# A change to a kernel

A Trainium2 kernel in raw Bass for eight cores. Each change is traced through the code before it is run; then its result is given, and at the end why.

## The inputs

From the reference program:

~~~python
D_MODEL = 1024
BATCH = 8
SEQ = 4096
DEPTH = 1
HEAD_DIM = 64
MIX_WIDTH = D_MODEL
ATT_WIDTH = MIX_WIDTH // 2
CONV_WIDTH = MIX_WIDTH - ATT_WIDTH
N_ATT_HEADS = ATT_WIDTH // HEAD_DIM
N_CONV_GROUPS = CONV_WIDTH // HEAD_DIM
N_GROUPS = N_ATT_HEADS + N_CONV_GROUPS
CONV_K = 3
D_FF = 256 * ((8 * D_MODEL // 3 + 255) // 256)
Q_BLOCK = 128
N_MOD = 9
EPS = 1e-6
IN_COLS = 3 * ATT_WIDTH + N_ATT_HEADS + 3 * CONV_WIDTH
def setup_inputs(seed: int = 0) -> dict:
    key = jax.random.key(seed)
    ks = jax.random.split(key, 20)
    f32 = jnp.float32
    D = D_MODEL
    def nrm(k, shape, fan_in):
        return jax.random.normal(k, shape, f32) * (fan_in ** -0.5)
    def gain(k, n):
        return 1.0 + 0.02 * jax.random.normal(k, (n,), f32)
    return {
        "x": jax.random.normal(ks[0], (BATCH, SEQ, D), f32),
        "c": jax.random.normal(ks[1], (BATCH, D), f32),
        "ada_w": nrm(ks[2], (D, N_MOD * D), D),
        "ada_b": 0.02 * jax.random.normal(ks[3], (N_MOD * D,), f32),
        "norm1_g": gain(ks[4], D),
        "ffn1_w_gate": nrm(ks[5], (D, D_FF), D),
        "ffn1_w_up": nrm(ks[6], (D, D_FF), D),
        "ffn1_w_down": nrm(ks[7], (D_FF, D), D_FF),
        "norm2_g": gain(ks[8], D),
        "w_in": nrm(ks[9], (D, IN_COLS), D),
        "forget_bias": 3.0 + 3.0 * jax.random.uniform(ks[10], (N_ATT_HEADS,), f32),
        "conv_w": nrm(ks[11], (CONV_K, CONV_WIDTH), CONV_K),
        "group_norm_g": gain(ks[12], MIX_WIDTH),
        "w_out": nrm(ks[13], (MIX_WIDTH, D), MIX_WIDTH),
        "norm3_g": gain(ks[14], D),
        "ffn2_w_gate": nrm(ks[15], (D, D_FF), D),
        "ffn2_w_up": nrm(ks[16], (D, D_FF), D),
        "ffn2_w_down": nrm(ks[17], (D_FF, D), D_FF),
        "final_g": gain(ks[18], D),
    }
~~~

## The kernel

This version passes the check below. Parts that the changes do not touch are left out, as marked.

~~~python
from contextlib import ExitStack
import numpy as np
import concourse.bass as bass
import concourse.mybir as mybir
from concourse.bass_utils import run_bass_kernel_spmd
F32 = mybir.dt.float32
BF16 = mybir.dt.bfloat16
AF = mybir.ActivationFunctionType
ALU = mybir.AluOpType
NB = 8
TB = 512
NFC = 22
EPS = 1e-6
NEG = -30000.0
FH = ((0, 12), (12, 10))
NSLOT = 5
NSLOT1 = 8
TAIL = 60
REST = 70
N_CONST = 19
IN_UNITS = [(0, 256), (256, 256), (512, 256), (768, 256), (1024, 256), (1280, 264),
            (1544, 256), (1800, 256), (2056, 256), (2312, 256), (2568, 256), (2824, 256)]
IN_ORDER = (4, 5, 0, 1, 2, 3, 8, 10, 6, 9, 11, 7)
class Eng:
    def __init__(self, e):
        self.e = e
        self.seen = {}
    def wait_ge(self, sem, n):
        if n > self.seen.get(id(sem), 0):
            self.e.wait_ge(sem, n)
            self.seen[id(sem)] = n
class Banks:
    def __init__(self, banks):
        self.banks = banks
        self.turn = {}
        self.until = {}
        self.bank = {}
        self.end = {}
    def next(self, ring):
        k = self.turn.get(ring, 0)
        self.turn[ring] = k + 1
        return ring[k % len(ring)]
    def take(self, name, b, sem, n):
        self.bank[name] = b
        before = self.until.get(b)
        self.until[b] = (sem, n)
        return before
    def close(self, name):
        self.end[name] = len(self.end) + 1
    def tile(self, name):
        return self.banks[self.bank[name]]
WIDE = (0, 1, 2, 3, 4, 5, 6, 7)
FRING = (6, 7)
EARLY = 4
FRING4 = (2, 6, 3, 7)
def build_program():
    nc = bass.Bass("TRN2", target_bir_lowering=False)
    def din(name, shape):
        return nc.dram_tensor(name, shape, F32, kind="ExternalInput")
# ... lines 60 to 72 left out
    out_d = nc.dram_tensor("outc", [NB, 128, 8 * TB], F32, kind="ExternalOutput")
    def dscr(name, shape, dt=BF16):
        return nc.dram_tensor(name, shape, dt, kind="Internal")
# ... lines 76 to 82 left out
    hm_d = dscr("hms", [NB, 128, 8 * TB])
    with ExitStack() as st:
        base = [nc.sbuf_base + (-nc.sbuf_base) % 64]
        def at(name, off, shape, dt):
            return nc.alloc_sbuf_tensor_at(name, shape, dt, offset=off)
        def room(nbytes):
            off = base[0]
            base[0] += nbytes + (-nbytes) % 32
            return off
        def sem(name):
            return st.enter_context(nc.semaphore(name))
# ... lines 94 to 96 left out
        KT = at("KT", o_arena, [128, 4, 8 * TB], BF16)
# ... lines 98 to 119 left out
        sl = [at(f"sl{k}", o_pt + 3072 + 1024 * k, [128, TB], BF16) for k in range(3)]
        csb = at("csb", o_pt, [128, TB], F32)
        y1 = [at(f"y1{k}", o_pt + 2048 + 2048 * k, [128, TB], F32) for k in range(2)]
        o_osb = room(4096)
        osb = [at(f"osb{k}", o_osb + 2048 * k, [128, TB], F32) for k in range(2)]
        o_sq = room(4096)
        sq = [at(f"sq{k}", (o_sq if k < 4 else o_osb) + 1024 * (k % 4), [128, TB], BF16) for k in range(8)]
        nt = [at(f"nt{k}", room(2048), [128, TB], F32) for k in range(2)]
        osq = [at(f"osq{k}", o_sq + 1024 * k, [128, TB], BF16) for k in range(2)]
        o_gsrc = room(8192)
        gsrc = [at(f"gsrc{k}", o_gsrc + 2048 * k, [128, TB], F32) for k in range(4)]
        ada_late = [at(f"ada_late{k}", o_gsrc + 4096 * k, [128, 1024], F32) for k in range(2)]
        rs = [at(f"rs{k}", room(2048), [128, TB], F32) for k in range(2)]
# ... lines 133 to 159 left out
        pbanks = [st.enter_context(nc.psum_tensor(f"pb{k}", [128, 512], F32)) for k in range(8)]
# ... lines 161 to 167 left out
        d_ada = [sem(f"d_ada{k}") for k in range(5)]
        d_adl = [sem(f"d_adl{k}") for k in range(2)]
        d_adg = [sem(f"d_adg{k}") for k in range(2)]
        d_x = [sem(f"d_x{k}") for k in range(2)]
        d_x1s = [sem(f"d_x1s{k}") for k in range(2)]
        d_x1l = [sem(f"d_x1l{k}") for k in range(2)]
        d_hms = [sem(f"d_hms{k}") for k in range(8)]
        d_hm7 = sem("d_hm7")
        d_hml = sem("d_hml")
        d_out = [sem(f"d_out{k}") for k in range(2)]
        pe_done = sem("pe_done")
        p_const, p_ones = sem("p_const"), sem("p_ones")
        a_scol, a_sq, a_ln, a_rs = sem("a_scol"), sem("a_sq"), sem("a_ln"), sem("a_rs")
        a_h1, a_h2, a_h3 = sem("a_h1"), sem("a_h2"), sem("a_h3")
        a_silu, a_th, a_csb, a_bsb, a_y1 = sem("a_silu"), sem("a_th"), sem("a_csb"), sem("a_bsb"), sem("a_y1")
        a_gsq, a_gln, a_grs, a_q, a_v = sem("a_gsq"), sem("a_gln"), sem("a_grs"), sem("a_q"), sem("a_v")
        a_gcs, a_gcl, a_gcr = sem("a_gcs"), sem("a_gcl"), sem("a_gcr")
# ... lines 185 to 189 left out
        v_yT, v_k, v_z, v_v, v_cum, v_g = sem("v_yT"), sem("v_k"), sem("v_z"), sem("v_v"), sem("v_cum"), sem("v_g")
        v_bias, v_po, v_out, v_f = sem("v_bias"), sem("v_po"), sem("v_out"), sem("v_f")
        G = Banks(pbanks)
# ... lines 193 to 198 left out
        def nkb_of(i):
            return 4 * i + 4
        def pair_steps(i):
            return [(pr, kb) for pr in range(4) for kb in range(nkb_of(i))]
        def step0(i):
            return sum(4 * nkb_of(j) for j in range(i))
        def norms_in_order():
            order = [("n1", 0), ("n1", 1), ("n1", 2)]
            for i in range(2, NB):
                order += [("n2", i - 1), ("n1", i + 1)]
            order.append(("n2", NB - 1))
            for i in range(1, NB):
                order.append(("n3", i - 1))
                if i < NB - 1:
                    order.append(("nf", i - 1))
            order += [("n3", NB - 1), ("nf", NB - 2), ("nf", NB - 1)]
            return order
        def ada_at(i, t):
            if i == 0:
                return range(32 + 16 * min(t, 11) // 11, 32 + 16 * min(t + 1, 11) // 11)
            if i == 1:
                return range(48 + 32 * t // NFC, 48 + 32 * (t + 1) // NFC)
            t += NFC * (i - 3)
            return range(80 + 64 * max(0, t) // 88, min(144, 80 + 64 * max(0, t + 1) // 88))
        def later(i, t, n):
            return (i + (t + n) // NFC, (t + n) % NFC)
        HALF_AT = {}
        LOAD_AT = {}
        for i_ in range(NB):
            for t_ in range(NFC):
                for k_ in ada_at(i_, t_):
                    if k_ % 8 == 7:
                        HALF_AT[later(i_, t_, 2 if i_ > 0 else 1)] = k_ // 8
                    if k_ % 2 == 1 and 24 <= k_ // 2 + 2 < 72:
                        LOAD_AT.setdefault(later(i_, t_, 1), []).append(k_ // 2 + 2)
        NORMS = norms_in_order()
        sq_before = {}
        for m, name in enumerate(NORMS):
            norm_no[name] = m
            sq_before[name] = 8 * m
        def tensor_program(e):
            pe = Eng(e)
            def open_group(name, sem, n, bank=None):
                before = G.take(name, G.next(WIDE) if bank is None else bank, sem, n)
                if before is not None:
                    pe.wait_ge(before[0], before[1])
                return G.tile(name)
            def close_group(mm, name):
                mm.then_inc(pe_done, 1)
                G.close(name)
            def unit(name):
                if name not in unit_no:
                    n = unit_no[name] = len(unit_no)
                    pe.wait_ge(d_ws[n % NSLOT], 16 * (n // NSLOT + 1))
                return wsl[unit_no[name] % NSLOT]
            def unit_used(name, group):
                unit_end[unit_no[name]] = G.end[group]
            def mod_half(n):
                v, hc = n // 2, n % 2
                pe.wait_ge(v_ada, 8 * n + 8)
                ps = open_group(("mod", v, hc), v_modc, n + 1)
                for f in range(4):
                    mm = e.matmul(ps[:, f:f + 1], mod_acc[n % 2][:, f * 128:(f + 1) * 128], ones_f[:, 0:1],
                                  start=True, stop=True)
                close_group(mm, ("mod", v, hc))
            def norm_stats(kind, i):
                m = norm_no[(kind, i)]
                ps = open_group((kind, i), a_ln, m + 1)
                for dc in range(8):
                    pe.wait_ge(a_sq, sq_before[(kind, i)] + dc + 1)
                    mm = e.matmul(ps[:], mean_b[:], sq[dc][:], start=(dc == 0), stop=(dc == 7))
                close_group(mm, (kind, i))
            def ffn1(i):
                for h, (f0, nf) in enumerate(FH):
                    for fc in range(f0, f0 + nf):
                        n = NFC * i + fc
                        for kind, W, sem in (("g1", W1g, a_silu), ("u1", W1u, v_act)):
                            if i == 0 and fc % 2 == 0:
                                pe.wait_ge(d_w1[fc + (kind == "u1")], 16)
                            ps = open_group((kind, i, fc), sem, n + 1)
                            for kc in range(8):
                                pe.wait_ge(a_h1, 8 * i + kc + 1)
                                mm = e.matmul(ps[:], W[:, fc, kc, :], hT[:, kc, :], start=(kc == 0), stop=(kc == 7))
                            close_group(mm, (kind, i, fc))
# ... lines 283 to 288 left out
                    for dc in range(8):
                        m = 16 * i + 8 * h + dc
                        ps = open_group(("d1", i, h, dc), v_dn1, m + 1)
                        if i == 0:
                            pe.wait_ge(d_wc1[dc], 16 * (h + 1))
                        else:
                            pe.wait_ge(d_ws1[dc], 16 * (2 * i + h - 1))
                        dv = wd1[m % NSLOT1][:, 0:nf * 128].rearrange("p (j d) -> p j d", j=nf)
                        for j in range(nf):
                            pe.wait_ge(v_act, NFC * i + f0 + j + 1)
                            mm = e.matmul(ps[:], dv[:, j, :], actT[:, j, :], start=(j == 0), stop=(j == nf - 1))
                        close_group(mm, ("d1", i, h, dc))
            def gn_conv(i, n):
                pe.wait_ge(a_gcs, 4 * i + n + 1)
                ps = open_group(("gc", i, n), a_gcl, 4 * i + n + 1, n % 2 if i <= EARLY else 2 * (n % 2))
                mm = e.matmul(ps[:], blk_b[:], sq[n % 2][:], start=True, stop=True)
                close_group(mm, ("gc", i, n))
            tile_no = [0]
            def in_proj(i):
                if i > 0:
                    pe.wait_ge(d_hml, 16 * i)
                v0v = unit(("in", i, 4))[:, 0:2048].rearrange("p (k f) -> p k f", k=8)
                v1v = unit(("in", i, 5))[:, 0:2112].rearrange("p (k f) -> p k f", k=8)
                for tt in range(4):
                    n = 4 * i + tt
                    for what, wv, nw, sem in (("v0", v0v, 256, a_v), ("v1", v1v, 264, v_v)):
                        ps = open_group((what, i, tt), sem, n + 1)
                        for kc in range(8):
                            if i == 0:
                                pe.wait_ge(a_h1, 8 * NB + kc + 1)
                            mm = e.matmul(ps[:, 0:nw], hT[:, kc, tt * 128:(tt + 1) * 128], wv[:, kc, :],
                                          start=(kc == 0), stop=(kc == 7))
# ... lines 321 to 323 left out
                for u in range(4):
# ... lines 325 to 339 left out
                    if u == 2:
                        pe.wait_ge(v_z, 3 * i + 3)
                        ps = open_group(("cum", i), v_cum, 2 * i + 2)
                        e.matmul(ps[:, 0:32], tri_f[:], sp_[:].rearrange("p a h -> p (a h)"), start=True, stop=True)
# ... lines 344 to 346 left out
                for cc in range(4):
                    for what, u0, sem in (("C", 8, a_csb), ("X", 10, v_u), ("B", 6, a_bsb)):
# ... lines 349 to 355 left out
                        unit_used(wname, (what, i, cc))
            def ffn2(i, rings):
                for h, (f0, nf) in enumerate(FH):
                    for j in range(nf):
                        fc = f0 + j
                        n = NFC * i + fc
                        for kind, sem in (("g2", v_sg), ("u2", v_act2)):
                            wname = (kind, i, fc // 2)
                            wv = unit(wname)[:, 0:2048].rearrange("p (k f) -> p k f", k=8)
                            ps = open_group((kind, i, fc), sem, n + 1, G.next(rings[-1]))
                            for kc in range(8):
                                pe.wait_ge(a_h3, 8 * i + kc + 1)
                                mm = e.matmul(ps[:], wv[:, kc, (fc % 2) * 128:(fc % 2 + 1) * 128], hF[:, kc, :],
                                              start=(kc == 0), stop=(kc == 7))
                                if kc == 7:
                                    close_group(mm, (kind, i, fc))
                                    unit_used(wname, (kind, i, fc))
                                yield (kind, i, fc) if kc == 7 else None
                    for dc in range(8):
                        wname = ("d2", i, h, dc)
                        dv = unit(wname)[:, 0:nf * 128].rearrange("p (j d) -> p j d", j=nf)
                        ps = open_group(("d2", i, h, dc), v_dn2, 16 * i + 8 * h + dc + 1, G.next(rings[-1]))
                        for j in range(nf):
                            pe.wait_ge(v_act2, NFC * i + f0 + j + 1)
                            mm = e.matmul(ps[:], dv[:, j, :], actT[:, j, :], start=(j == 0), stop=(j == nf - 1))
                            if j == nf - 1:
                                close_group(mm, ("d2", i, h, dc))
                                unit_used(wname, ("d2", i, h, dc))
                            yield ("d2", i, h, dc) if j == nf - 1 else None
            def attention(i):
                steps = pair_steps(i)
                nkb = nkb_of(i)
                rings = [FRING4 if i <= EARLY else FRING]
                fgen = ffn2(i - 1, rings) if i > 0 else iter(())
                done = [0]
                def fill(upto, key):
                    while done[0] < upto:
                        name = next(fgen)
                        done[0] += 1
                        if name is not None:
                            closed.setdefault(key, []).append(name)
                def qk(s):
                    pr, kb = steps[s]
                    dq = kb - 4 * i
                    n0 = max(0, dq) * 128
                    pe.wait_ge(a_q, 4 * i + pr + 1)
                    pe.wait_ge(v_k, 4 * (kb // 4) + pr + 1)
                    t = tile_no[0] % 2 if i > EARLY else 0
                    tile_no[0] += 1
                    both = []
                    for half in range(2):
                        ps = open_group(("s", i, s, half), a_p, 2 * (step0(i) + s) + half + 1, 2 * t + half)
                        both.append(ps)
                    for half in range(2):
                        b0 = 64 * half
                        mm = e.matmul(both[half][:, n0:TB], KT[b0:b0 + 64, pr, kb * 128:(kb + 1) * 128],
                                      qT[b0:b0 + 64, pr, n0:TB], start=True, stop=(dq < 0))
                        if dq < 0:
                            close_group(mm, ("s", i, s, half))
                    if dq >= 0:
                        for half in range(2):
                            mm = e.matmul(both[half][:, n0:n0 + 128], ident_b[:], mask_b[:], start=False, stop=True)
                            close_group(mm, ("s", i, s, half))
                def pv(s):
                    pr, kb = steps[s]
                    n0 = max(0, kb - 4 * i) * 128
                    for half in range(2):
                        k = 2 * (step0(i) + s) + half
                        if kb == 0:
                            open_group(("po", i, pr, half), v_po, 8 * i + 2 * pr + half + 1, 4 + half)
                        po = G.tile(("po", i, pr, half))
                        pe.wait_ge(a_v, 4 * i + 4)
                        pe.wait_ge(v_v, 4 * i + 4)
                        pe.wait_ge(p_ones, 1)
                        pe.wait_ge(a_p, k + 1)
                        c0 = 2 * half
                        mm = e.matmul(po[:, n0:TB], Vc[:, kb, pr, c0:c0 + 128], pt[(2 * s + half) % 6][:, n0:TB],
                                      start=(kb == 0), stop=(kb == nkb - 1))
                        if kb == nkb - 1:
                            close_group(mm, ("po", i, pr, half))
                def gn_att(pr):
                    pe.wait_ge(a_gsq, 8 * i + 2 * pr + 2)
                    t = tile_no[0] % 2 if i > EARLY else 0
                    tile_no[0] += 1
                    ps = open_group(("ga", i, pr), a_gln, 4 * i + pr + 1, 2 * t)
                    e.matmul(ps[:], wa_b[0:65, :], osq[0][0:65, :], start=True, stop=False)
                    mm = e.matmul(ps[:], wb_b[:], osq[1][:], start=False, stop=True)
                    close_group(mm, ("ga", i, pr))
                total = 528 - TAIL if i > 0 else 0
                if i == NB - 1:
                    total = 528 - TAIL - REST
                qk(0)
                for s in range(len(steps)):
                    if s + 1 < len(steps) and i > EARLY:
                        qk(s + 1)
                    fill(total * (2 * s + 1) // (2 * len(steps)), (i, s))
                    if s + 1 < len(steps) and i <= EARLY:
                        qk(s + 1)
                    pv(s)
                    fill(total * (2 * s + 2) // (2 * len(steps)), (i, s))
                    if s >= nkb and s % nkb == 2:
                        gn_att(s // nkb - 1)
                    if s == 3 or (s == 5 and i > 0):
# ... lines 459 to 466 left out
                gn_att(3)
                if i > 0:
                    fill(total + TAIL, (i, last))
                rings.append(WIDE)
                return fgen
            def out_proj(i):
                for dc in range(8):
                    wname = ("o", i, dc // 2)
                    wv = unit(wname)[:, 0:2048].rearrange("p (k f) -> p k f", k=8)
                    ps = open_group(("out", i, dc), v_out, 8 * i + dc + 1)
                    for n_, kc in enumerate((4, 5, 6, 7, 0, 1, 2, 3)):
                        pe.wait_ge(v_yT, 12 * i + (kc - 3 if kc >= 4 else 4 + 2 * kc + 2))
                        mm = e.matmul(ps[:], wv[:, kc, (dc % 2) * 128:(dc % 2 + 1) * 128], yT[:, kc, :],
                                      start=(n_ == 0), stop=(n_ == 7))
                    close_group(mm, ("out", i, dc))
                    unit_used(wname, ("out", i, dc))
                    if dc == 2 and 0 < i < NB - 1:
                        norm_stats("nf", i - 1)
            pe.wait_ge(p_const, N_CONST)
            norm_stats("n1", 0)
            for n in range(4):
                mod_half(n)
# ... lines 489 to 505 left out
        def scalar_program(e):
            act = Eng(e)
            def group(name):
                act.wait_ge(pe_done, G.end[name])
                return G.tile(name)
            def square(kind, i, dc):
                name = (kind, i)
                if kind == "n1":
                    act.wait_ge(d_x[i % 2], 16 * (i // 2 + 1))
                    if i >= 3:
                        act.wait_ge(d_hms[dc], 16 * (i - 2))
                elif kind == "n2":
                    act.wait_ge(v_dn1, 16 * i + 8 + dc + 1)
                elif kind == "n3":
                    act.wait_ge(pe_done, G.end[("ga", i, 3)])
                    act.wait_ge(v_out, 8 * i + dc + 1)
                else:
                    act.wait_ge(pe_done, G.end[("ga", min(i + 1, NB - 1), 3)])
                    act.wait_ge(v_yT, 12 * min(i + 2, NB))
                    act.wait_ge(v_dn2, 16 * i + 8 + dc + 1)
                m = norm_no[name]
                if m > 0:
                    act.wait_ge(pe_done, G.end[NORMS[m - 1]])
                e.activation(sq[dc][:], xb[i % 2][:, dc, :], AF.Square).then_inc(a_sq, 1)
            def rstd(kind, i):
                m = norm_no[(kind, i)]
# ... lines 532 to 546 left out
            def h1(i):
                if i > 0:
                    act.wait_ge(pe_done, G.end[("u1", i - 1, NFC - 1)])
                for dc in range(8):
                    act.wait_ge(v_nm1, 8 * i + dc + 1)
                    c0 = dc if i < NB else 24 + dc
                    e.activation(hT[:, dc, :], nt[dc % 2][:], AF.Identity, bias=modc[:, c0:c0 + 1],
                                 scale=1.0).then_inc(a_h1, 1)
            def h2(i, dc):
                n = 8 * (i - 1) + dc
                act.wait_ge(v_nm2, n + 1)
                if i < NB - 1:
                    dst = sq[dc][:]
                else:
                    dst = h7[:, dc, :]
                e.activation(dst, nt[dc % 2][:], AF.Identity, bias=modc[:, 24 + dc:25 + dc],
                             scale=1.0).then_inc(a_h2, 1)
            def store_h2(i, dc):
                n = 8 * (i - 1) + dc
                act.wait_ge(a_h2, n + 1)
                e.dma_start(out=hm_d[i][:, dc * TB:(dc + 1) * TB], in_=sq[dc][:]).then_inc(d_hms[dc], 16)
            def h3(i, dc):
                act.wait_ge(v_nm3, 8 * i + dc + 1)
                if i == 0 and dc == 0:
                    act.wait_ge(d_hm7, 16)
                e.activation(hF[:, dc, :], nt[dc % 2][:], AF.Identity, bias=modc[:, 48 + dc:49 + dc],
                             scale=1.0).then_inc(a_h3, 1)
            def load_rows(i, t):
                for p in LOAD_AT.get((i, t), ()):
                    act.wait_ge(v_ada, 2 * p - 2)
                    e.dma_start(out=ada_late[p % 2][:], in_=ada_d[p // 8, p // 4 % 2, p % 4]).then_inc(d_adg[p % 2], 16)
            def ffn1(i):
                for fc in range(NFC):
# ... lines 580 to 586 left out
                        square("n2", i - 1, 2 * fc - 1)
                    if i > 1 and fc == 6:
                        rstd("n2", i - 1)
                    if i > 1 and 7 <= fc <= 10:
                        h2(i - 1, 2 * fc - 14)
                        h2(i - 1, 2 * fc - 13)
                    if i > 1 and 8 <= fc <= 11:
                        store_h2(i - 1, 2 * fc - 16)
                        store_h2(i - 1, 2 * fc - 15)
                    if 16 <= fc <= 19:
                        square("n1", i + 1, 2 * fc - 32)
                        square("n1", i + 1, 2 * fc - 31)
                rstd("n1", i + 1)
                h1(i + 1)
            gcr = [nt[0], nt[1], rs[0], rs[1]]
            def gc_square(i, n):
                act.wait_ge(v_cv, 4 * i + n + 1)
                if n >= 2:
                    act.wait_ge(pe_done, G.end[("gc", i, n - 2)])
                e.activation(sq[n % 2][:], gsrc[n][:], AF.Square).then_inc(a_gcs, 1)
            def gc_rstd(i, n0):
                if i == 0:
                    act.wait_ge(v_nm1, 8 * NB + 8)
# ... lines 610 to 613 left out
                for n in range(n0, n0 + 2):
                    ps = group(("gc", i, n))
                    e.activation(gcr[n][:], ps[:], AF.Ln, bias=EPS, scale=1.0).then_inc(a_gcl, 1)
                for n in range(n0, n0 + 2):
                    act.wait_ge(a_gcl, 4 * i + n + 1)
                    e.activation(gcr[n][:], gcr[n][:], AF.Exp, scale=-0.5).then_inc(a_gcr, 1)
            def gn_ln(i, pr):
                k = 4 * i + pr
                ps = group(("ga", i, pr))
                act.wait_ge(v_yT, 12 * i + (4 + 2 * pr if pr > 0 else 0))
                e.activation(gnr[:], ps[:], AF.Ln, bias=0.0, scale=1.0).then_inc(a_gln, 1)
                act.wait_ge(a_gln, k + 1)
                e.activation(gnr[:], gnr[:], AF.Exp, scale=-0.5).then_inc(a_grs, 1)
            def in_proj(i):
                kind, j = ("n2", NB - 1) if i == 0 else ("n3", i - 1)
                def norm_h(dc):
                    if i == 0:
                        h2(j, dc)
                    else:
                        h3(j, dc)
# ... lines 634 to 653 left out
                for cc in range(4):
# ... lines 655 to 662 left out
                    ps = group(("B", i, cc))
                    act.wait_ge(v_yT, 12 * i)
                    e.copy(gsrc[cc][:], ps[:]).then_inc(a_bsb, 1)
                    act.wait_ge(v_u, m + 1)
                    e.activation(y1[cc % 2][:], ubuf[cc % 2][:, 2:TB + 2], AF.Identity,
                                 scale=vecs[:, 48 + cc:49 + cc]).then_inc(a_y1, 1)
            def tanh(name):
                _, i, fc = name
                n = NFC * i + fc
                ps = group(name)
                act.wait_ge(v_sg, n - 1)
                e.activation(th[n % 2][:], ps[:], AF.Tanh, scale=0.5).then_inc(a_th, 1)
            def tanhs(key):
                for name in closed.get(key, ()):
                    if name[0] == "g2":
                        tanh(name)
            def ga_square(i, pr):
                act.wait_ge(v_po, 8 * i + 2 * pr + 2)
                if pr > 0:
                    act.wait_ge(pe_done, G.end[("ga", i, pr - 1)])
                else:
                    act.wait_ge(pe_done, G.end[("gc", i, 3)])
                e.activation(osq[0][0:65, :], osb[0][0:65, :], AF.Square).then_inc(a_gsq, 1)
                e.activation(osq[1][:], osb[1][:], AF.Square).then_inc(a_gsq, 1)
            def attention(i):
                steps = pair_steps(i)
                nkb = nkb_of(i)
                act.wait_ge(v_bias, i + 1)
                for s, (pr, kb) in enumerate(steps):
                    n0 = max(0, kb - 4 * i) * 128
                    if s == 0:
                        act.wait_ge(v_u, 4 * i + 4)
                    elif s <= 2:
                        act.wait_ge(v_cv, 4 * i + 2 + s)
                    for half in range(2):
                        k = 2 * (step0(i) + s) + half
                        h = 2 * pr + half
                        ps = group(("s", i, s, half))
                        e.activation(pt[(2 * s + half) % 6][:, n0:TB], ps[:, n0:TB], AF.Exp, bias=biasT[:, kb, h:h + 1],
                                     scale=0.125).then_inc(a_p, 1)
                    if s == 2:
                        gc_square(i, 0)
                        gc_square(i, 1)
                    if s == 4:
                        gc_rstd(i, 0)
                        gc_square(i, 2)
                        gc_square(i, 3)
                    if s == (4 if i == 0 else 6):
                        gc_rstd(i, 2)
                    if s >= nkb and s % nkb == 1:
                        ga_square(i, s // nkb - 1)
                    if s >= nkb and s % nkb == 3:
                        gn_ln(i, s // nkb - 1)
                    if s > 0:
                        tanhs((i, s - 1))
                tanhs((i, len(steps) - 1))
                ga_square(i, 3)
                tanhs((i, len(steps)))
                gn_ln(i, 3)
            def out_proj(i):
                if 0 < i < NB - 1:
                    for dc in range(8):
                        square("nf", i - 1, dc)
                    rstd("nf", i - 1)
                for dc in range(8):
                    square("n3", i, dc)
# ... lines 729 to 754 left out
        def vector_program(e):
            dve = Eng(e)
            def group(name):
                dve.wait_ge(pe_done, G.end[name])
                return G.tile(name)
# ... lines 760 to 799 left out
            def mod_derive(l):
                e.scalar_tensor_tensor(acol[:, l * 8:(l + 1) * 8], modc[:, (3 * l + 1) * 8:(3 * l + 2) * 8], 1.0,
                                       vecs[:, l * 8:(l + 1) * 8], ALU.add, ALU.mult).then_inc(v_mods, 1)
            def mod_gate(l):
                e.tensor_scalar(gcol[:, l * 8:(l + 1) * 8], modc[:, (3 * l + 2) * 8:(3 * l + 3) * 8],
                                (0.5, 1.0, 0.25)[l], None, ALU.mult).then_inc(v_mods, 1)
# ... lines 806 to 818 left out
            def nt_free(kind, i):
                if kind == "n1":
                    dve.wait_ge(a_h1, 8 * i + 8)
                elif kind == "n2":
                    dve.wait_ge(a_h2, 8 * i)
                else:
                    dve.wait_ge(a_h3, 8 * i + 8)
            def ada_hook(i, t):
                for k in ada_at(i, t):
                    ada_row(k)
                if (i, t) in HALF_AT:
                    mod_half(HALF_AT[(i, t)])
# ... lines 831 to 863 left out
            def gc_scale(i, n):
                dve.wait_ge(a_gcr, 4 * i + n + 1)
                e.scalar_tensor_tensor(yT[:, 4 + n, :], gsrc[n][:], vecs[:, 36 + n:37 + n], gcr[n][:],
                                       ALU.mult, ALU.mult).then_inc(v_yT, 1)
            def final_scale(i, dc):
                dve.wait_ge(a_rs, norm_no[("nf", i)] + 1)
                e.scalar_tensor_tensor(xb[i % 2][:, dc, :], xb[i % 2][:, dc, :], vecs[:, 24 + dc:25 + dc],
                                       rs[1][:], ALU.mult, ALU.mult).then_inc(v_fx, 1)
# ... lines 872 to 945 left out
            def ffn2_part(key):
                for name in closed.get(key, ()):
                    i = name[1]
                    ps = group(name)
                    if name[0] == "g2":
                        n = NFC * i + name[2]
                        dve.wait_ge(a_th, n + 1)
                        e.scalar_tensor_tensor(sg2[n % 2][:], th[n % 2][:], 1.0, ps[:],
                                               ALU.add, ALU.mult).then_inc(v_sg, 1)
                    elif name[0] == "u2":
                        n = NFC * i + name[2]
                        f0 = 0 if name[2] < 12 else 12
                        dve.wait_ge(v_sg, n + 1)
                        if name[2] == 12:
                            dve.wait_ge(pe_done, G.end[("d2", i, 0, 7)])
                        e.tensor_tensor(actT[:, name[2] - f0, :], ps[:], sg2[n % 2][:],
                                        ALU.mult).then_inc(v_act2, 1)
                    else:
                        _, i, h, dc = name
                        dve.wait_ge(v_mods, 6)
                        if h == 1:
                            dve.wait_ge(v_dn2, 16 * i + dc + 1)
                        e.scalar_tensor_tensor(xb[i % 2][:, dc, :], ps[:], gcol[:, 16 + dc:17 + dc],
                                               xb[i % 2][:, dc, :], ALU.mult, ALU.add).then_inc(v_dn2, 1)
            def po_copy(i, pr):
                if pr > 0:
                    dve.wait_ge(a_gsq, 8 * i + 2 * pr)
                    dve.wait_ge(v_yT, 12 * i + 4 + 2 * pr)
                dve.wait_ge(a_f, i + 1)
                for half, np_ in ((0, 65), (1, 128)):
                    h = 2 * pr + half
                    ps = group(("po", i, pr, half))
                    e.tensor_tensor(osb[half][0:np_, :].rearrange("p (a t) -> p a t", a=4),
                                    ps[0:np_, :].rearrange("p (a t) -> p a t", a=4),
                                    fsc[0:np_, :, h][:, :, None].broadcast_to([np_, 4, 128]),
                                    ALU.mult).then_inc(v_po, 1)
            def ga_scale(i, pr):
                dve.wait_ge(a_grs, 4 * i + pr + 1)
                dve.wait_ge(v_po, 8 * i + 2 * pr + 2)
                for half in range(2):
                    b0 = 64 * half
                    e.scalar_tensor_tensor(yT[b0:b0 + 64, pr, :], osb[half][b0:b0 + 64, :],
                                           vecs[b0:b0 + 64, 32 + pr:33 + pr], gnr[b0:b0 + 64, :],
                                           ALU.mult, ALU.mult).then_inc(v_yT, 1)
            def attention(i):
                steps = pair_steps(i)
                nkb = nkb_of(i)
                for s in range(len(steps)):
                    if s >= nkb and s % nkb == 0:
                        po_copy(i, s // nkb - 1)
                    ffn2_part((i, s))
                    if s == 4 or (s == 6 and i > 0):
                        gc_scale(i, s - 4)
                        gc_scale(i, s - 3)
                        if i == 0:
                            gc_scale(i, 2)
                            gc_scale(i, 3)
                    if s >= nkb and s % nkb == 3:
                        ga_scale(i, s // nkb - 1)
                po_copy(i, 3)
                ffn2_part((i, len(steps)))
                ga_scale(i, 3)
            def out_proj(i):
                dve.wait_ge(v_mods, 4)
                if i > 0:
                    dve.wait_ge(d_x1l[i % 2], 16 * ((i + 1) // 2))
                for dc in range(8):
                    ps = group(("out", i, dc))
                    e.scalar_tensor_tensor(xb[i % 2][:, dc, :], ps[:], gcol[:, 8 + dc:9 + dc],
                                           xb[i % 2][:, dc, :], ALU.mult, ALU.add).then_inc(v_out, 1)
                    if 0 < i < NB - 1 and dc >= 4:
                        final_scale(i - 1, 2 * dc - 8)
                        final_scale(i - 1, 2 * dc - 7)
# ... lines 1019 to 1037 left out
            nt_free("n3", NB - 2)
            dve.wait_ge(v_yT, 12 * NB)
            for dc in range(8):
                nm("n3", NB - 1, dc)
# ... lines 1042 to 1052 left out
            def converted(source):
                c = conv_no[source]
                sp.wait_ge(d_conv[c % 8], 16 * (c // 8 + 1))
            def load_d1(i, h):
                nf = FH[h][1]
                for dc in range(8):
                    m = 16 * i + 8 * h + dc
                    sp.wait_ge(pe_done, G.end[("d1", (m - 8) // 16, (m - 8) // 8 % 2, dc)])
                    sp.wait_ge(d_s1s[dc], 16 * (h + 1))
                    e.dma_start(out=wd1[dc][:, 0:nf * 128],
                                in_=s1d[h * 8 + dc][:, 0:nf * 128]).then_inc(d_ws1[dc], 16)
            def keep_d1(h):
                nf = FH[h][1]
                for dc in range(8):
                    sp.wait_ge(d_wc1[dc], 16 * (h + 1))
                    e.dma_start(out=s1d[h * 8 + dc][:, 0:nf * 128],
                                in_=wd1[dc][:, 0:nf * 128]).then_inc(d_s1s[dc], 16)
            def load(name, src, ncol, source):
                n = unit_no[name]
                if n >= NSLOT:
                    sp.wait_ge(pe_done, unit_end[n - NSLOT])
                elif n < 4:
                    sp.wait_ge(pe_done, G.end[("d1", NB - 1, 1, min(4, (4224 * (n + 1) - 1) // 3072))])
                else:
                    sp.wait_ge(v_modc, 18)
                converted(source)
                e.dma_start(out=wsl[n % NSLOT][:, 0:ncol], in_=src).then_inc(d_ws[n % NSLOT], 16)
            def load_ada(v):
                for p in range(8 * v, 8 * v + 8):
                    if v < 2:
                        if p >= 5:
                            sp.wait_ge(v_ada, 2 * p - 8)
                        e.dma_start(out=ada_early[p % 5][:], in_=ada_d[v, p // 4 % 2, p % 4]).then_inc(d_ada[p % 5], 16)
                    else:
                        sp.wait_ge(v_ada, max(32, 2 * p - 2))
                        e.dma_start(out=ada_late[p % 2][:], in_=ada_d[v, p // 4 % 2, p % 4]).then_inc(d_adl[p % 2], 16)
            def load_x(i):
                if i >= 2:
                    sp.wait_ge(d_x1s[i % 2], 16 * (i // 2))
                if i >= 3:
                    sp.wait_ge(v_nm2, 8 * (i - 2))
                src = x_d[i] if i < NB else x1_d[0]
                e.dma_start(out=xb[i % 2][:].rearrange("p a t -> p (a t)"), in_=src).then_inc(d_x[i % 2], 16)
            def store_x1(i):
                sp.wait_ge(v_dn1, 16 * i + 16)
                e.dma_start(out=x1_d[i], in_=xb[i % 2][:].rearrange("p a t -> p (a t)")).then_inc(d_x1s[i % 2], 16)
# ... lines 1099 to 1128 left out
        def gpsimd_program(e):
            gp = Eng(e)
            count = [0]
            def const(op):
                op.then_inc(p_const, 1)
                count[0] += 1
                gp.wait_ge(p_const, count[0])
            def load_w1(u):
                src = w1g_d if u % 2 == 0 else w1u_d
                W = W1g if u % 2 == 0 else W1u
                k = u // 2
                e.dma_start(out=W[:, 2 * k:2 * k + 2, :, :].rearrange("p a k f -> p (a k f)"),
                            in_=src[k]).then_inc(d_w1[u], 16)
# ... lines 1142 to 1165 left out
            def cast_d1(h):
                nf = FH[h][1]
                for dc in range(8):
                    if h == 1:
                        gp.wait_ge(pe_done, G.end[("d1", 0, 0, dc)])
                        gp.wait_ge(d_s1s[dc], 16)
                    elif dc >= 5:
                        gp.wait_ge(v_ada, 32)
                    e.dma_start(out=wd1[dc][:, 0:nf * 128],
                                in_=w1d_d[h * 8 + dc][:, 0:nf * 128]).then_inc(d_wc1[dc], 16)
            def conv(name, out_ap, in_ap):
                c = conv_no[name] = len(conv_no)
                if c >= 8:
                    gp.wait_ge(d_conv[c % 8], 16 * (c // 8))
                e.dma_start(out=out_ap, in_=in_ap).then_inc(d_conv[c % 8], 16)
            todo = [(("in", u), sin[u][:, 0:8 * IN_UNITS[u][1]], win_d[u][:, 0:8 * IN_UNITS[u][1]]) for u in IN_ORDER]
            todo += [(("o", u), sout[u], wout_d[u]) for u in range(4)]
            for h, (f0, nf) in enumerate(FH):
                for u in range(f0 // 2, (f0 + nf) // 2):
                    todo += [(("g2", u), s2g[u], w2g_d[u]), (("u2", u), s2u[u], w2u_d[u])]
                for k in range(8 * h, 8 * h + 8):
                    todo.append((("d2", k), s2d[k][:, 0:nf * 128], w2d_d[k][:, 0:nf * 128]))
            gp.wait_ge(v_ada, 28)
            for u in range(12):
                load_w1(u)
            cast_d1(0)
            for u in range(12, 22):
                load_w1(u)
            cast_d1(1)
            for c, (name, out_ap, in_ap) in enumerate(todo):
                t = 2 * NFC + 128 * c // len(todo)
                gp.wait_ge(pe_done, G.end[("u1", t // NFC, t % NFC)])
                conv(name, out_ap, in_ap)
            gp.wait_ge(pe_done, G.end[("u1", NB - 1, NFC - 1)])
            e.memset(Vc[:, :, :, 64:66], 1.0).then_inc(p_ones, 1)
            def load_h(i):
                gp.wait_ge(pe_done, G.end[("B", i - 1, 3)])
                if i < NB - 1:
                    for dc in range(8):
                        gp.wait_ge(d_hms[dc], 16 * i)
                else:
                    gp.wait_ge(d_hm7, 16)
                e.dma_start(out=hT[:].rearrange("p a t -> p (a t)"), in_=hm_d[i]).then_inc(d_hml, 16)
            def load_x1(i):
                if i == 1:
                    gp.wait_ge(d_x1s[1], 16 * (NB // 2))
                    gp.wait_ge(v_nm2, 8 * (NB - 1))
                else:
                    gp.wait_ge(d_out[i % 2], 16 * (i // 2))
                e.dma_start(out=xb[i % 2][:].rearrange("p a t -> p (a t)"), in_=x1_d[i]).then_inc(d_x1l[i % 2], 16)
            def store_out(i):
                gp.wait_ge(v_fx, 8 * i + 8)
                e.dma_start(out=out_d[i], in_=xb[i % 2][:].rearrange("p a t -> p (a t)")).then_inc(d_out[i % 2], 16)
            gp.wait_ge(a_h2, 8 * (NB - 1))
            e.dma_start(out=hm_d[NB - 1], in_=h7[:].rearrange("p a t -> p (a t)")).then_inc(d_hm7, 16)
            load_x1(1)
            for i in range(NB):
# ... lines 1223 to 1228 left out
            for dc in range(8):
                gp.wait_ge(v_fx, 8 * (NB - 1) + dc + 1)
                e.dma_start(out=out_d[NB - 1][:, dc * TB:(dc + 1) * TB], in_=xb[(NB - 1) % 2][:, dc, :]).then_inc(d_out[1], 16)
            gp.wait_ge(d_out[0], 16 * (NB // 2))
            gp.wait_ge(d_out[1], 16 * (NB // 2 - 1 + 8))
        with nc.Block() as block:
            block.tensor(tensor_program)
# ... lines 1236 to 1240 left out
_CACHE = {}
def _col(v):
    return np.ascontiguousarray(np.asarray(v, np.float32).reshape(-1, 128).T)
def _units(w, first, ncol):
    return w[:, first:first + ncol].reshape(8, 128, ncol).transpose(1, 0, 2).reshape(128, 8 * ncol)
def _ffn_resident(w):
    return np.ascontiguousarray(w.reshape(8, 128, 11, 2, 128).transpose(2, 1, 3, 0, 4).reshape(11, 128, 2048))
def _down(w):
    out = np.zeros((16, 128, 1536), np.float32)
    for h, (f0, nf) in enumerate(FH):
        for dc in range(8):
            t = w[f0 * 128:(f0 + nf) * 128, dc * 128:(dc + 1) * 128].reshape(nf, 128, 128)
            out[h * 8 + dc, :, 0:nf * 128] = t.transpose(1, 0, 2).reshape(128, nf * 128)
    return out
# ... lines 1255 to 1296 left out
~~~

## The check

Each version is built for the chip and then run in the instruction-level simulator with its race detector on. The run must end, and the outputs must be finite and agree with the reference within bounds. A version can fail by a data race, a semaphore race, a deadlock, NaN or inf, wrong values, a read of memory that it has not written, or a refusal by the build. The simulator fills memory that was never written with NaN and refuses most reads of bytes that still belong to an earlier tile.

## Change 1, to the kernel above

~~~diff
--- before.py
+++ after.py
@@ -123,6 +123,7 @@
         o_osb = room(4096)
         osb = [at(f"osb{k}", o_osb + 2048 * k, [128, TB], F32) for k in range(2)]
         o_sq = room(4096)
+        sq4 = [at(f"sq4{k}", (o_sq, o_osb)[k], [128, 4 * TB], BF16) for k in range(2)]
         sq = [at(f"sq{k}", (o_sq if k < 4 else o_osb) + 1024 * (k % 4), [128, TB], BF16) for k in range(8)]
         nt = [at(f"nt{k}", room(2048), [128, TB], F32) for k in range(2)]
         osq = [at(f"osq{k}", o_sq + 1024 * k, [128, TB], BF16) for k in range(2)]
@@ -171,7 +172,7 @@
         d_x = [sem(f"d_x{k}") for k in range(2)]
         d_x1s = [sem(f"d_x1s{k}") for k in range(2)]
         d_x1l = [sem(f"d_x1l{k}") for k in range(2)]
-        d_hms = [sem(f"d_hms{k}") for k in range(8)]
+        d_hms = [sem(f"d_hms{k}") for k in range(2)]
         d_hm7 = sem("d_hm7")
         d_hml = sem("d_hml")
         d_out = [sem(f"d_out{k}") for k in range(2)]
@@ -231,6 +232,9 @@
                         HALF_AT[later(i_, t_, 2 if i_ > 0 else 1)] = k_ // 8
                     if k_ % 2 == 1 and 24 <= k_ // 2 + 2 < 72:
                         LOAD_AT.setdefault(later(i_, t_, 1), []).append(k_ // 2 + 2)
+        KORDER = (4, 5, 6, 7, 0, 1, 2, 3)
+        YT_AT = [6, 8, 10, 12, 1, 2, 3, 4]
+        NLATE = 7
         NORMS = norms_in_order()
         sq_before = {}
         for m, name in enumerate(NORMS):
@@ -300,7 +304,7 @@
                         close_group(mm, ("d1", i, h, dc))
             def gn_conv(i, n):
                 pe.wait_ge(a_gcs, 4 * i + n + 1)
-                ps = open_group(("gc", i, n), a_gcl, 4 * i + n + 1, n % 2 if i <= EARLY else 2 * (n % 2))
+                ps = open_group(("gc", i, n), a_gcl, 4 * i + n + 1, n % 2 if 1 <= i <= EARLY else 2 * (n % 2))
                 mm = e.matmul(ps[:], blk_b[:], sq[n % 2][:], start=True, stop=True)
                 close_group(mm, ("gc", i, n))
             tile_no = [0]
@@ -385,7 +389,7 @@
             def attention(i):
                 steps = pair_steps(i)
                 nkb = nkb_of(i)
-                rings = [FRING4 if i <= EARLY else FRING]
+                rings = [FRING4 if 1 <= i <= EARLY else FRING]
                 fgen = ffn2(i - 1, rings) if i > 0 else iter(())
                 done = [0]
                 def fill(upto, key):
@@ -400,7 +404,7 @@
                     n0 = max(0, dq) * 128
                     pe.wait_ge(a_q, 4 * i + pr + 1)
                     pe.wait_ge(v_k, 4 * (kb // 4) + pr + 1)
-                    t = tile_no[0] % 2 if i > EARLY else 0
+                    t = 0 if 1 <= i <= EARLY else tile_no[0] % 2
                     tile_no[0] += 1
                     both = []
                     for half in range(2):
@@ -435,7 +439,7 @@
                             close_group(mm, ("po", i, pr, half))
                 def gn_att(pr):
                     pe.wait_ge(a_gsq, 8 * i + 2 * pr + 2)
-                    t = tile_no[0] % 2 if i > EARLY else 0
+                    t = 0 if 1 <= i <= EARLY else tile_no[0] % 2
                     tile_no[0] += 1
                     ps = open_group(("ga", i, pr), a_gln, 4 * i + pr + 1, 2 * t)
                     e.matmul(ps[:], wa_b[0:65, :], osq[0][0:65, :], start=True, stop=False)
@@ -446,10 +450,10 @@
                     total = 528 - TAIL - REST
                 qk(0)
                 for s in range(len(steps)):
-                    if s + 1 < len(steps) and i > EARLY:
+                    if s + 1 < len(steps) and not 1 <= i <= EARLY:
                         qk(s + 1)
                     fill(total * (2 * s + 1) // (2 * len(steps)), (i, s))
-                    if s + 1 < len(steps) and i <= EARLY:
+                    if s + 1 < len(steps) and 1 <= i <= EARLY:
                         qk(s + 1)
                     pv(s)
                     fill(total * (2 * s + 2) // (2 * len(steps)), (i, s))
@@ -470,16 +474,25 @@
                 rings.append(WIDE)
                 return fgen
             def out_proj(i):
-                for dc in range(8):
+                def part(dc, n0, n1):
                     wname = ("o", i, dc // 2)
                     wv = unit(wname)[:, 0:2048].rearrange("p (k f) -> p k f", k=8)
-                    ps = open_group(("out", i, dc), v_out, 8 * i + dc + 1)
-                    for n_, kc in enumerate((4, 5, 6, 7, 0, 1, 2, 3)):
-                        pe.wait_ge(v_yT, 12 * i + (kc - 3 if kc >= 4 else 4 + 2 * kc + 2))
+                    if n0 == 0:
+                        open_group(("out", i, dc), v_out, 8 * i + dc + 1)
+                    ps = G.tile(("out", i, dc))
+                    for n_ in range(n0, n1):
+                        kc = KORDER[n_]
+                        pe.wait_ge(v_yT, 12 * i + YT_AT[kc])
                         mm = e.matmul(ps[:], wv[:, kc, (dc % 2) * 128:(dc % 2 + 1) * 128], yT[:, kc, :],
                                       start=(n_ == 0), stop=(n_ == 7))
-                    close_group(mm, ("out", i, dc))
-                    unit_used(wname, ("out", i, dc))
+                    if n1 == 8:
+                        close_group(mm, ("out", i, dc))
+                        unit_used(wname, ("out", i, dc))
+                for dc in range(8):
+                    if dc == 0:
+                        for d in range(4):
+                            part(d, 0, NLATE)
+                    part(dc, NLATE if dc < 4 else 0, 8)
                     if dc == 2 and 0 < i < NB - 1:
                         norm_stats("nf", i - 1)
             pe.wait_ge(p_const, N_CONST)
@@ -513,7 +526,7 @@
                 if kind == "n1":
                     act.wait_ge(d_x[i % 2], 16 * (i // 2 + 1))
                     if i >= 3:
-                        act.wait_ge(d_hms[dc], 16 * (i - 2))
+                        act.wait_ge(d_hms[dc // 4], 16 * (i - 2))
                 elif kind == "n2":
                     act.wait_ge(v_dn1, 16 * i + 8 + dc + 1)
                 elif kind == "n3":
@@ -561,10 +574,6 @@
                     dst = h7[:, dc, :]
                 e.activation(dst, nt[dc % 2][:], AF.Identity, bias=modc[:, 24 + dc:25 + dc],
                              scale=1.0).then_inc(a_h2, 1)
-            def store_h2(i, dc):
-                n = 8 * (i - 1) + dc
-                act.wait_ge(a_h2, n + 1)
-                e.dma_start(out=hm_d[i][:, dc * TB:(dc + 1) * TB], in_=sq[dc][:]).then_inc(d_hms[dc], 16)
             def h3(i, dc):
                 act.wait_ge(v_nm3, 8 * i + dc + 1)
                 if i == 0 and dc == 0:
@@ -590,9 +599,6 @@
                     if i > 1 and 7 <= fc <= 10:
                         h2(i - 1, 2 * fc - 14)
                         h2(i - 1, 2 * fc - 13)
-                    if i > 1 and 8 <= fc <= 11:
-                        store_h2(i - 1, 2 * fc - 16)
-                        store_h2(i - 1, 2 * fc - 15)
                     if 16 <= fc <= 19:
                         square("n1", i + 1, 2 * fc - 32)
                         square("n1", i + 1, 2 * fc - 31)
@@ -991,8 +997,8 @@
                 steps = pair_steps(i)
                 nkb = nkb_of(i)
                 for s in range(len(steps)):
-                    if s >= nkb and s % nkb == 0:
-                        po_copy(i, s // nkb - 1)
+                    if s % nkb == nkb - 1:
+                        po_copy(i, s // nkb)
                     ffn2_part((i, s))
                     if s == 4 or (s == 6 and i > 0):
                         gc_scale(i, s - 4)
@@ -1002,7 +1008,6 @@
                             gc_scale(i, 3)
                     if s >= nkb and s % nkb == 3:
                         ga_scale(i, s // nkb - 1)
-                po_copy(i, 3)
                 ffn2_part((i, len(steps)))
                 ga_scale(i, 3)
             def out_proj(i):
@@ -1192,17 +1197,26 @@
             for u in range(12, 22):
                 load_w1(u)
             cast_d1(1)
+            def store_h2(i, hc):
+                gp.wait_ge(a_h2, 8 * (i - 1) + 4 * hc + 4)
+                e.dma_start(out=hm_d[i][:, 4 * hc * TB:4 * (hc + 1) * TB], in_=sq4[hc][:]).then_inc(d_hms[hc], 16)
+            stored = 1
             for c, (name, out_ap, in_ap) in enumerate(todo):
                 t = 2 * NFC + 128 * c // len(todo)
+                while stored < NB - 1 and t >= NFC * (stored + 1) + 9:
+                    store_h2(stored, 0)
+                    store_h2(stored, 1)
+                    stored += 1
                 gp.wait_ge(pe_done, G.end[("u1", t // NFC, t % NFC)])
                 conv(name, out_ap, in_ap)
+            assert stored == NB - 1
             gp.wait_ge(pe_done, G.end[("u1", NB - 1, NFC - 1)])
             e.memset(Vc[:, :, :, 64:66], 1.0).then_inc(p_ones, 1)
             def load_h(i):
                 gp.wait_ge(pe_done, G.end[("B", i - 1, 3)])
                 if i < NB - 1:
-                    for dc in range(8):
-                        gp.wait_ge(d_hms[dc], 16 * i)
+                    for hc in range(2):
+                        gp.wait_ge(d_hms[hc], 16 * i)
                 else:
                     gp.wait_ge(d_hm7, 16)
                 e.dma_start(out=hT[:].rearrange("p a t -> p (a t)"), in_=hm_d[i]).then_inc(d_hml, 16)
~~~

### Trace

1. The hunks in order.
 - `sq4`: two [128, 2048] BF16 views on `o_sq` and `o_osb`.
 - `d_hms`: 8 semaphores become 2.
 - `KORDER`, `YT_AT`, `NLATE`: new constants.
 - `gn_conv`: at i = 0 the banks go from 0/1 to 0/2.
 - `attention` (tensor): `rings`, tile `t` in `qk` and `gn_att`, and the place of `qk(s + 1)` change for i = 0 only.
 - `out_proj` (tensor): split into `part`, with the first four groups opened together.
 - `square`: waits on `d_hms[dc // 4]`.
 - scalar `store_h2` and its calls are removed.
 - vector `attention`: `po_copy` moves from `s % nkb == 0` to `s % nkb == nkb - 1`.
 - gpsimd: `store_h2` is added among the conversions; `load_h` waits on two semaphores.

2. `sq4`. `sq[k]` lies at `o_sq + 1024 * k` for k < 4 and at `o_osb + 1024 * (k % 4)` above. `sq4[hc]` is 2048 BF16 = 4096 bytes, exactly the four tiles sq[4hc..4hc+3], and both rooms are 4096 bytes. No space is added. h2 writes `sq[dc]` as [128, 512] BF16, so the columns of `hm_d[i]` from `4 * hc * TB` receive the dc's in order. Layout closes.

3. Does the moved store read `sq` late enough? `gp.wait_ge(a_h2, 8 * (i - 1) + 4 * hc + 4)`: for i = 1, hc = 0 it is 4, hc = 1 it is 8; for i = 6 it is 44 and 48. h2 increments `a_h2` once per dc, starting at i = 1, so the four tiles are written. Closes.

4. Is `sq` overwritten before the store ends? The next writer after h2(i) is `square("n1", i + 2, dc)` at fc 16 of ffn1(i+1). It waits `d_hms[dc // 4]` at `16 * (i + 2 - 2)` = 16i, the full count of store i. The next store on that semaphore needs h2(i+1), which the scalar engine reaches after that wait, so two stores never share a semaphore in flight. The Trainium skill warns about exactly that sharing, and it does not arise here. `load_h(i)` waits 16i on both halves. Closes.

5. Are all six stores emitted, without a cycle? `todo` has 12 + 4 + 22 + 16 = 54 entries. c = 4 gives t = 44 + 9 = 53 = 22·2 + 9, so store 1 is issued there. c = 51 gives t = 44 + 120 = 164 ≥ 163, so store 6 is issued and `stored` is 7; the assert holds. Before c = 4 the last wait is for u1(2, 7) (c = 3: t = 51), and the store then needs h2 at fc 7 to 10. The PE reaches those without the squares of fc 16. Closes.

6. Banks at i = 0. Score tiles alternate between 0/1 and 2/3; po uses 4 and 5; `fgen` is empty. `qk(4)` has tile 0, so gc 0 in bank 0 waits for exp(4), which the scalar engine runs before `gc_rstd(i, 0)`. `qk(5)` takes banks 2/3; bank 2's last user is an odd gc, consumed in `gc_rstd` at scalar step 4, before exp(5). Where the four `gn_conv` calls stand is left out; the scalar order printed permits all of them at s = 3. With no fill at i = 0, `qk(s + 1)` still precedes `pv(s)`, so the `pt` ring of six is guarded as follows: qk(s) is issued after pv(s - 2), and PE matmuls complete in order. Closes.

7. `out_proj`. `YT_AT` gives 1..4 for kc 4..7 and 6, 8, 10, 12 for kc 0..3, the old `kc - 3` and `4 + 2 * kc + 2`. Index 7 of `KORDER` is kc 3. Parts 0..3 run n_ 0..6, start at n_ = 0, and finish with n_ = 7 and `stop`. Four WIDE banks are distinct, so no open accumulation shares a bank. Units o0 and o1 are marked used only at `n1 == 8`. Closes.

8. `po_copy` moved. Is the last pv already issued on the PE at that step? pv(s) with kb = nkb - 1 closes the po group, and DVE waits `G.end[("po", i, pr, half)]`. That is satisfiable by itself. Its other waits for pr > 0 are unchanged:
 `dve.wait_ge(a_gsq, 8 * i + 2 * pr)` and `dve.wait_ge(v_yT, 12 * i + 4 + 2 * pr)`.
 The second asks for four `gc_scale` and all `ga_scale` up to pr - 1.

9. Run for i = 1, nkb = 8. s = 7: po_copy(0), no wait on `v_yT`. `gc_scale` runs at s = 4 and s = 6, so `v_yT` is 16. s = 11 (11 % 8 = 3): ga_scale(0), 18. s = 15: po_copy(1) needs 12 + 6 = 18. Met. For every i ≥ 1, `nkb - 1` is later than 3 in the block, so ga_scale(pr - 1) stands first.

10. Run for i = 0, nkb = 4. Here `nkb - 1` = 3 coincides with the `s % nkb == 3` of `ga_scale`.
 - s = 3: po_copy(0), pr = 0. `s >= nkb` is false, so no ga_scale.
 - s = 4: `gc_scale` 0, 1, 2, 3; `v_yT` = 4.
 - s = 5, 6: nothing that raises `v_yT`.
 - s = 7: the body begins `if s % nkb == nkb - 1: po_copy(i, s // nkb)`, so po_copy(1) is emitted first, with a wait for `v_yT` ≥ 0 + 4 + 2 = 6.
 - s = 7, further down: `if s >= nkb and s % nkb == 3: ga_scale(i, s // nkb - 1)` emits ga_scale(0), which alone lifts `v_yT` from 4 to 6.
 The wait precedes its own producer in one instruction stream.

11. Could another engine raise `v_yT`, or the wait be skipped? The printed increments are `gc_scale` and `ga_scale`, both DVE, 4 + 8 = 12 per block, which matches the waits at `12 * i`. `Eng.wait_ge` skips only when a value at least as large was already waited for on this semaphore; attention(0) is the first block, and a wait for 6 cannot have been passed with `v_yT` at 4. The old placement put po_copy(1) at s = 8, after ga_scale(0) at s = 7. The Trainium skill's PSUM page calls the VectorE queue strict FIFO, so ga_scale(0) cannot pass the blocked wait.

12. Consequence: DVE stops at s = 7 of block 0. po_copy(1) never raises `v_po`, so scalar `ga_square(0, 1)` waits for 4, the PE waits in `gn_att(1)` for `a_gsq`, and the later blocks never start. This happens on every schedule.

13. Ranking: the first phase with the moved stores closes, as do the banks and the split projection. The self-wait on `v_yT` in attention block 0 is certain and is the only fault found. The forecast is a hang.

Verdict before the run: it deadlocks (chance of passing: 3 in 100).

### Result

The version read memory that it had not written, or went out of bounds.

~~~text
RuntimeError: Attempt to read data for sbuf tensor sq40_96 (id: 59) accessed memory that's potentially conflicting with
  - sq0_98 (line 87, 
~~~

## Trying a fix

The message refuses a read through sq40_96, the new sq4[0], because its bytes still belong to sq0_98; the rest is cut. Gpsimd's store_h2 reads sq4[hc], but nothing printed writes that tensor: h2 writes sq[dc], a separate tensor at the same bytes. Equal offsets and the a_h2 wait are right, yet the simulator tracks the tensor that wrote the bytes. The line in_=sq4[hc][:] set it off. h2 has to write through sq4; its printed sq values have only that store as reader, while the squares and their matmuls keep sq. The sq4[1] half is mended by the same line. The run stopped before attention, so step 10's separate fault stands: in block 0 at s = 7, po_copy(1) waits for v_yT 6 ahead of ga_scale(0), which supplies it. Putting ga_scale first keeps po_copy early.

~~~diff
--- before.py
+++ after.py
@@ -570,5 +570,5 @@
                 act.wait_ge(v_nm2, n + 1)
                 if i < NB - 1:
-                    dst = sq[dc][:]
+                    dst = sq4[dc // 4][:, (dc % 4) * TB:(dc % 4 + 1) * TB]
                 else:
                     dst = h7[:, dc, :]
@@ -998,4 +998,6 @@
                 nkb = nkb_of(i)
                 for s in range(len(steps)):
+                    if s >= nkb and s % nkb == 3:
+                        ga_scale(i, s // nkb - 1)
                     if s % nkb == nkb - 1:
                         po_copy(i, s // nkb)
@@ -1007,6 +1009,4 @@
                             gc_scale(i, 2)
                             gc_scale(i, 3)
-                    if s >= nkb and s % nkb == 3:
-                        ga_scale(i, s // nkb - 1)
                 ffn2_part((i, len(steps)))
                 ga_scale(i, 3)
~~~

Four h2 writes of 512 columns cover each sq4 half before its store, and the next squares claim the bytes again after d_hms. No count or space changes. In block 0, ga_scale(0) now raises v_yT to 6 before po_copy(1). For later blocks ga_scale moves ahead of ffn2_part, but its gn_att and gn_ln producers need only earlier parts. The main risk is an ordering in left-out lines, which this run did not reach. Chance of passing: 82 in 100.

The patched version passed the check.

The run confirms that stores of `sq4` pass once h2 writes through `sq4`; it was not run on a chip. That hunk cures the refusal by name only: the bytes moved stay the same. The `ga_scale` hunk removes block 0's wait ahead of its producer; no run tested it alone. Both parts of the change stay. In blocks 1 to 7 `ga_scale` also moves ahead of `ffn2_part`, an order that the fault did not ask for.

## Why change 1 failed

The rule that decides comes from the section on the check: most reads of bytes that still belong to an earlier tile are refused, whatever semaphores order them. Before the change, h2 and the scalar `store_h2` both used `sq[dc]`, so writer and reader shared a tensor.

The second fault follows from in-order issue: a wait that stands ahead of its only remaining producer in one engine's stream never ends. The old `po_copy` at s = 8 stood behind `ga_scale` at s = 7.

On a chip the aliased store would read the right bytes: `gp.wait_ge(a_h2, 8 * (i - 1) + 4 * hc + 4)` follows all four writes and the layout is contiguous. Only the checker objects to this access. The wait of `po_copy(0, 1)` on a `ga_scale` behind it would hang a chip too (not run).

The trace in hindsight. Step 2 counts the bytes rightly, but its conclusion "Layout closes." took equal addresses as enough. Step 3 repeated the slip with "so the four tiles are written": written, but under another name.

The failing run stopped before the hang of steps 10 to 12, because the first store comes during ffn1, ahead of attention. Steps 10 and 11 hold on recount. The patched version passed with `ga_scale` first, which agrees with them, though no run showed the hang itself. Step 13's "only fault found" left out the store, and "the first phase with the moved stores closes" is false: the store fault is met first. The verdict of a deadlock therefore missed the result.

Step 12 misplaces the stop of the PE. In the s = 8 body, `pv(8)` opens the po group of pr = 2 on bank 4 and waits for `v_po` at 3, the release by po_copy(0, 1). That comes before `gn_att(1)` at s = 10, so the PE would stop in `pv(8)`; the hang itself is unchanged.

To carry over. When a change adds a second tensor over existing bytes, check that each read uses the name under which the bytes were last written, not only that addresses and semaphores agree. Then rank it by program phase against any later hang.
